# A change to a kernel

A Trainium2 kernel in raw Bass. Each change is traced through the code before it is run; then its result is given, and at the end why.

## The inputs

From the reference program:

~~~python
D_MODEL = 1024
BATCH = 1
SEQ = 512
DEPTH = 1
CHUNK = 64
Q_BLOCK = 128
PLE_DIM = 256
D_MIX = D_MODEL
D_ATTN = D_MIX // 2
D_CONV = D_MIX - D_ATTN
N_HEADS_A = 4
HEAD_DIM_V = D_ATTN // N_HEADS_A
HEAD_DIM_QK = HEAD_DIM_V // 2
CONV_WIDTH = 3
N_IN_PARTS = 8
D_IN = 4 * D_ATTN + 4 * D_CONV
EPS = 1e-6
SUBLN_EPS = 1e-5
DEPTH_2 = 2
N_MIXERS = 2
FOURIER_GROUPS = 4
FOURIER_GROUP_DIM = D_MODEL // FOURIER_GROUPS
RET_HEADS = 4
RET_QK_DIM = D_MODEL // RET_HEADS
RET_V_DIM = 2 * RET_QK_DIM
RET_CHUNK = 128
ROPE_BASE = 10000.0
D_FF = -(-8 * D_MODEL // (3 * 256)) * 256
_drawn_inputs = setup_inputs
def setup_inputs(seed=0):
    out = dict(first_inputs(seed))
    for name, value in second_inputs(seed + 1).items():
        if name != "x":
            out[name + "_2"] = value
    return out
def setup_inputs(seed=0):
    import zlib
    import numpy as np
    out = dict(_drawn_inputs(seed))
    spreads = {}
    factors = {'lambda_k1': 4.164,
     'lambda_q2': 4.39,
     'subln_gain': 6.354,
     'post_norm_gain': 4.275,
     'ple_norm_gain': 7.597,
     'b_ada_2': 5.312,
     'norm_mix_g_2': 44.333,
     'norm_ffn_g_2': 8.0,
     'final_norm_g_2': 8.049,
     'b_ada_final_2': 4.289}
    for name, (base, spread) in spreads.items():
        noise = np.random.default_rng([zlib.crc32(name.encode()), seed]).standard_normal(out[name].shape)
        drawn = base * np.exp(spread * noise) if base else spread * noise
        out[name] = __import__('jax').numpy.asarray(drawn.astype(out[name].dtype))
    for name, factor in factors.items():
        out[name] = (out[name] * factor).astype(out[name].dtype)
    return out
~~~

## The kernel

This version passes the check below. Parts that the changes do not touch are left out, as marked.

~~~python
import concourse.bass as bass
from concourse import mybir
from contextlib import ExitStack
P = 128
S = 512
D = 1024
KD = D // P
NH = 4
FF = 2816
FT = FF // P
NF = S // 2 + 2
HALF = (12, FT - 12)
TB = S // P
RING = 4
LAM_INIT = 0.2
# ... lines 16 to 21 stand in the diff
                  ("c", KD), ("b_ada", N_ADA * KD), ("mix", 2 * KD), ("ffn", 2 * KD), ("lam", 4 * 64),
                  ("slope", NH), ("ident", P)):
    COL[_name] = NCOL
    NCOL += _n
def gemm_order(K, M, ks=None, first_outer=True):
    ks = list(ks or range(K))
    out = []
    m0 = 0
    if first_outer:
        m0 = 4
        out += [(k, m) for k in ks[:-2] for m in range(4)]
        out += [(k, m) for m in range(4) for k in ks[-2:]]
    return out + [(k, m) for m in range(m0, M) for k in ks]
ATT_KS = (0, 1, 2, 4, 5, 6, 7, 3)
CH = {}
_c = 0
for _name, _n in (("body", 8 * NH), ("out", 8), ("ple", 2), ("gate", 8), ("dft1", 1), ("dft2", 4), ("fout", 8),
                  ("up0a", 24), ("down0a", 12), ("up0b", 20), ("down0b", 10),
                  ("ret", 12), ("retbody", 16 * (NH - 1)), ("retout", 4),
                  ("up1a", 24), ("down1a", 12), ("up1b", 20), ("down1b", 10)):
    CH[_name] = _c
    _c += _n
N_CHUNK = _c
TI = {}
_c = 0
for _name, _n in (("body", 8 * NH), ("out", 8), ("ple", 8), ("gate", 8), ("dft1", 8), ("dft2", 8), ("fout", 8),
                  ("up0a", 24), ("down0a", 8), ("up0b", 20), ("down0b", 8),
                  ("ret", 20), ("retbody", 28 * (NH - 1)), ("retout", 8),
                  ("up1a", 24), ("down1a", 8), ("up1b", 20), ("down1b", 8)):
    TI[_name] = _c
    _c += _n
AUX = {}
_c = 0
for _name, _n in (("pre", 1), ("body", 7 * NH), ("post", 1), ("ada4", 1), ("ple", 1), ("four", 1), ("ada5", 1),
                  ("ada6", 1), ("ffn0", 1), ("ada7", 1), ("ada", 6), ("rnorm", 1),
                  ("ret", NH), ("ffn1", 1), ("final", 1)):
    AUX[_name] = _c
    _c += _n
class At:
    def __init__(self, i=None, **per):
        self.i, self.per = i, per
    def __call__(self, kind, n):
        return n if self.i is None else self.i * self.per[kind] + n
class Head(At):
    def __call__(self, kind, n):
        ahead = self.per[kind] if kind in ("aux", "four", "three", "one", "sixteen") else 0
        return super().__call__(kind, n + ahead)
    def before(self):
        return At(self.i, **self.per)
def build(nc, W, ADA, XT, PT, COLS, DIST, ROPE, DECAY, OUT):
# ... lines 72 to 74 left out
    with ctx:
# ... lines 76 to 99 left out
        banks = ctx.enter_context(nc.psum_tensor("banks", [P, 8, 512], fp32))
        aux = banks[:, 7, :]
# ... lines 102 to 165 left out
            sem(n) for n in ("rot", "rot_hi", "rot_ready", "v_mean", "vv_hi", "v_ready", "gg_t", "pd", "pd_hi",
                             "y_sq", "y_qs", "y_r", "y_f", "y_hi", "y_ready"))
        out_done = sem("out_done")
        block = ctx.enter_context(nc.Block())
        NORMS = dict(pre=0, post=1, ple=2, four=3, ffn0=4, rnorm=5, ffn1=6, final=7)
        def col(name, n=0, k=1):
            return cols[:, COL[name] + n:COL[name] + n + k]
        def wait_tile(eng, at, t):
            eng.wait_ge(tile_ready, at("tile", t + 1))
        def read_out(ins, t):
            ins.then_inc(bank_read[t % 4], 1)
        def wait_read(eng, at, t):
            eng.wait_ge(bank_read[t % 4], at("bank", t // 4 + 1))
        flat = At()
        @block.sync
        def _(sp):
            def load_w(at, c, first=False):
                if not first:
                    sp.wait_ge(wlo, at("chunk", c - RING + 1))
                src = W[c] if at.i is None else W[bass.ds(at("chunk", c), 1), :, :].rearrange("a p n -> (a p) n")
                sp.dma_start(w_raw[:, c % RING, :], src).then_inc(raw_in[c % RING], 16)
            def load_ada(at, a, first=False):
                if not first:
                    sp.wait_ge(ada_sum, at("ada", a - ADA_RING + 1))
                src = ADA[a] if at.i is None else ADA[bass.ds(at("ada", a), 1), :, :].rearrange("a p n -> (a p) n")
                sp.dma_start(ada_raw[:, a % ADA_RING, :], src).then_inc(ada_in[a % ADA_RING], 16)
            for m in range(KD):
                sp.dma_start(X[:, m, :], XT[:, m, :]).then_inc(x_in[m], 16)
            pos = [0, 0]
            def load(at, k):
                load_w(at, pos[0], at.i is None and pos[0] < RING)
                pos[0] += 1
                for _ in range(k):
                    load_ada(at, pos[1], at.i is None and pos[1] < ADA_RING)
                    pos[1] += 1
            def straight(*steps):
                for k in steps:
                    load(flat, k)
            def turns(n, chunks, k):
                with sp.Fori(0, n) as i:
                    for _ in range(chunks):
                        load(At(i, chunk=chunks, ada=chunks * k), k)
                pos[0] += (n - 1) * chunks
                pos[1] += (n - 1) * chunks * k
            straight(*[0] * ADA_LAG, 1, 1, 1, 1)
            turns(9, 4, 1)
# ... lines 212 to 218 stand in the diff
            for m in range(KD):
                sp.wait_ge(x_done, m + 1)
                sp.dma_start(OUT[:, m, :], X[:, m, :]).then_inc(out_done, 16)
            sp.wait_ge(out_done, 16 * KD)
        @block.gpsimd
        def _(pool):
            def lo_part(at, c, first=False):
                pool.wait_ge(whi, at("chunk", c + 1))
                pool.tensor_tensor(w_lo[:, c % RING, :], w_raw[:, c % RING, :],
                                   w_hi[:, c % RING, :].bitcast(fp32), ALU.subtract).then_inc(wlo, 1)
            n = N_CHUNK // 4
            with pool.Fori(0, n) as i:
                at = At(i, chunk=4)
                for s in range(4):
                    lo_part(at, s)
            for c in range(4 * n, N_CHUNK):
                lo_part(flat, c)
        @block.scalar
        def _(act):
            act.dma_start(cols[:, :], COLS).then_inc(cols_in, 16)
            act.dma_start(dist, DIST).then_inc(dist_in, 16)
            def split_w(at, c, first=False):
                if c >= N_CHUNK:
                    return
                act.wait_ge(raw_in[c % RING], at("slot", 16 * (c // RING + 1)))
                if not first:
                    act.wait_ge(w_used, at("chunk", c - RING + 1))
                act.activation(w_hi[:, c % RING, :], w_raw[:, c % RING, :], ACT.Copy).then_inc(whi, 1)
            def square(at, v, m, src):
                if m >= 3:
                    act.wait_ge(sq_added, 6 * v + m - 2)
                dst = sqsum[:, :] if m == 0 else sq[:, m % 2, :]
                act.activation(dst, src, ACT.Square).then_inc(sq_ready, 1)
            def rsqrt(u, n, eps, done, at=flat):
                act.preload_act_table_set("natural_log_exp_and_others")
                act.wait_ge(aux_ready, at("aux", u + 1))
                act.activation(rinv[:, :], aux, ACT.Ln, bias=eps, scale=1.0 / n).then_inc(aux_free, 1)
                act.wait_ge(aux_free, at("aux", u + 1))
                act.activation(rinv[:, :], rinv[:, :], ACT.Exp, scale=-0.5).then_inc(done, 1)
            def norm_hi(v, shift, c=None, first_chunks=False, after=None):
                for m in range(KD):
                    if first_chunks and m in (1, 2, 3):
                        split_w(flat, m, True)
                    if m == 4 and c is not None:
                        split_w(flat, c)
                    act.wait_ge(h_ready, 8 * v + m + 1)
# ... lines 265 to 275 left out
            rsqrt(AUX["pre"], D, eps6, r_ready)
# ... lines 277 to 287 left out
            def weights_hi(at, b):
                n = (b + 1) * P
                act.wait_ge(aux_ready, at("aux", AUX["body"] + 1 + b + 1))
                act.activation(b_hi[:, 9 + b % 2, 0:n], aux[:, 0:n], ACT.Copy).then_inc(wt_hi, 1)
            with act.Fori(0, NH) as i:
                at = At(i, chunk=8, slot=32, tile=8, bank=2, aux=7, unit=4, one=1, two=2, eight=8)
# ... lines 294 to 302 left out
                act.wait_ge(aux_ready, at("aux", AUX["body"] + 1))
                act.activation(b_hi[:, 8, :], aux, ACT.Copy).then_inc(v_hi, 1)
# ... lines 305 to 326 left out
                rsqrt(AUX["body"] + 5, P, eps5, o_r, at)
# ... lines 328 to 348 left out
            for m in range(2):
                if m == 0:
                    rsqrt(AUX["post"], D, eps6, r_ready)
# ... lines 352 to 377 left out
            for n in range(8):
                if n not in (3, 7):
                    split_w(flat, c0 + n + 4)
                if n == 1:
                    rsqrt(AUX["ple"], D, eps6, r_ready)
# ... lines 383 to 391 left out
            rsqrt(AUX["four"], D, eps6, r_ready)
# ... lines 393 to 423 left out
            def up_body(at, c, t, j):
                for n in range(2):
                    split_w(at, c + 2 * n + 4)
                    wait_tile(act, at, t + 2 * n)
                    act.activation(T2[:, n, :], banks[:, (t + 2 * n) % 4, :], ACT.Tanh, scale=0.5).then_inc(hid_t, 1)
                    split_w(at, c + 2 * n + 5)
                    act.wait_ge(hid_f, at("hid", j + n + 1))
                    if at.i is None:
                        dst = b_hi[:, j % FT % HALF[0] + n, :]
                    else:
                        dst = b_hi[:, bass.ds(at("hid", j % FT % HALF[0] + n), 1), :].rearrange("p a s -> p (a s)")
                    act.activation(dst, HD[:, n, :], ACT.Copy, scale=0.5).then_inc(hid_hi, 1)
            def swiglu(layer, v):
                rsqrt(AUX[f"ffn{layer}"], D, eps6, r_ready)
                norm_hi(2 + 2 * layer, vector(6 * layer + 3), CH[f"up{layer}a"] + 3)
                for part, n_hid in zip("ab", HALF):
                    c, t = CH[f"up{layer}{part}"], TI[f"up{layer}{part}"]
                    j = layer * FT + (0 if part == "a" else HALF[0])
                    first = 1 if part == "a" else 0
                    if first:
                        up_body(flat, c, t, j)
                    with act.Fori(0, n_hid // 2 - first) as i:
                        at = At(i, chunk=4, slot=16, tile=4, hid=2)
                        up_body(at, c + 4 * first, t + 4 * first, j + 2 * first)
                    c, t = CH[f"down{layer}{part}"], TI[f"down{layer}{part}"]
                    for n in range(n_hid):
                        if part == "a" or n < n_hid - 1:
                            split_w(flat, c + n + 4)
                        if part == "b":
                            done = [m for m in range(KD) if down_last(n_hid, m) == n]
# ... lines 454 to 459 left out
            rsqrt(AUX["rnorm"], D, eps6, r_ready)
# ... lines 461 to 499 left out
            def group_norm(at, t, c, early):
# ... lines 501 to 508 left out
                rsqrt(AUX["ret"], 4 * P, eps6, y_r, at)
# ... lines 510 to 514 left out
            RB = dict(chunk=16, slot=64, tile=28, bank=7, aux=1, four=4, three=3, one=1)
# ... lines 516 to 519 left out
            with act.Fori(0, NH - 1) as i:
# ... lines 521 to 527 left out
            group_norm(At(NH - 1, **RB), t0 - 4, CH["retout"] + 3 - 16 * (NH - 1), False)
# ... lines 529 to 536 left out
            rsqrt(AUX["final"], D, eps6, r_ready)
# ... lines 538 to 541 left out
        def _(dve):
# ... lines 543 to 547 left out
            steps = [0]
            def ada(at=flat, k=1):
                for _ in range(k):
                    a = steps[0]
                    steps[0] += 1
                    f = a % KD
                    dve.wait_ge(ada_in[a % ADA_RING], at("adaslot", 16 * (a // ADA_RING + 1)))
                    src = ada_raw[:, a % ADA_RING, :]
                    if f == 0:
                        ins = dve.tensor_scalar(ada_acc[:, :], src, cact[:, 0:1], None, ALU.mult)
                    else:
                        dve.wait_ge(ada_sum, at("ada", a))
                        ins = dve.scalar_tensor_tensor(out=ada_acc[:, :], in0=src, scalar=cact[:, f:f + 1],
                                                       in1=ada_acc[:, :], op0=ALU.mult, op1=ALU.add)
                    ins.then_inc(ada_sum, 1)
            def ada_out(u, g, at=flat):
                dve.wait_ge(aux_ready, at("aux", u + 1))
                if at.i is None:
                    dst, b = mod[:, KD * g:KD * g + KD], col("b_ada", KD * g, KD)
                else:
                    dst = mod[:, bass.ds(at("eight", KD * g), KD)]
                    b = cols[:, bass.ds(at("eight", COL["b_ada"] + KD * g), KD)]
                dve.tensor_tensor(dst, aux[:, 0:KD], b, ALU.add).then_inc(aux_free, 1)
# ... lines 571 to 646 left out
            A0 = AUX["body"]
            def softmax_a(at, b):
# ... lines 649 to 654 left out
                dve.wait_ge(sc_read, at("eight", 2 * b + 2))
                link(dve.tensor_reduce(mx, SC[:, b % 2, :, 0:n], AX.X, ALU.max), at)
                dve.tensor_scalar(nmx, mx, -1.0, None, ALU.mult).then_inc(nm_ready, 1)
            def softmax_b(at, b):
                n = (b + 1) * P
                dve.wait_ge(ex_ready, at("eight", 2 * b + 2))
                link(dve.reciprocal(rrec, rsum), at)
                link(dve.tensor_scalar(c1[:, 0:1], rrec[:, 1:2], neglam, None, ALU.mult), at)
                if b >= 2:
                    dve.wait_ge(aux_ready, at("aux", A0 + 1 + b - 2 + 1))
# ... lines 665 to 667 left out
            def weights_lo(at, b):
                n = (b + 1) * P
                dve.wait_ge(wt_hi, at("unit", b + 1))
                dve.tensor_tensor(b_lo[:, 9 + b % 2, 0:n], aux[:, 0:n], b_hi[:, 9 + b % 2, 0:n].bitcast(fp32),
# ... lines 672 to 674 left out
            with dve.Fori(0, NH) as i:
                at = At(i, chunk=8, tile=8, bank=2, aux=7, unit=4, one=1, two=2, eight=8, link=per_link,
                        ada=8, adaslot=64)
                link(dve.tensor_scalar(bias, dist, cols[:, bass.ds(i + COL["slope"], 1)], None, ALU.mult), at)
                ada(at, 2)
                softmax_a(at, 0)
                ada(at, 1)
# ... lines 682 to 688 left out
                dve.tensor_tensor(b_lo[:, 8, :], aux, b_hi[:, 8, :].bitcast(fp32), ALU.subtract).then_inc(aux_free, 1)
# ... lines 690 to 708 left out
                ada(at, 1)
                weights_lo(at, 3)
                ada(at, 2)
# ... lines 712 to 722 left out
                ada(at, 2)
# ... lines 724 to 734 left out
                ada_out(A0 + 6, 0, at)
# ... lines 736 to 738 left out
            steps[0] = 8 * NH
# ... lines 740 to 744 left out
            for n in range(8):
                ada()
# ... lines 747 to 757 left out
            for m in range(KD):
# ... lines 759 to 769 left out
                if m == 2:
                    ada_out(AUX["ada4"], 4)
# ... lines 772 to 774 left out
            ada(k=4)
            dve.wait_ge(r_ready, 3)
            dve.wait_ge(aux_free, AUX["body"] + 7 * NH)
# ... lines 778 to 783 left out
            ada(k=2)
# ... lines 785 to 798 left out
            td = TI["dft1"]
            def z_group(g):
                for z in range(2 * g, 2 * g + 2):
                    dve.wait_ge(z_hi, z + 1)
                    read_out(dve.tensor_tensor(b_lo[:, z, :], banks[:, (td + z) % 4, :],
                                               b_hi[:, z, :].bitcast(fp32), ALU.subtract), td + z)
            norm_apply("four", 1, vector(0), lambda m: z_group((m - 3) // 2) if m in (3, 5, 7) else None)
            z_group(3)
            t0 = TI["dft2"]
            def fourier_lo(g):
                for n in range(2):
                    dve.wait_ge(f_hi, 2 * g + n + 1)
                    dve.tensor_tensor(a_lo[:, 2 * g + n, :], FM[:, 2 * (g % 2) + n, :],
                                      a_hi[:, 2 * g + n, :].bitcast(fp32), ALU.subtract).then_inc(f_ready, 1)
            ada(k=2)
            for g in range(NH):
                tz, tc = t0 + 2 * g, t0 + 2 * g + 1
                zs, flipped, cs = FU[:, 2 * (g % 2), :], FU[:, 2 * (g % 2) + 1, :], banks[:, tc % 4, :]
                A, B = FM[:, 2 * (g % 2), :], FM[:, 2 * (g % 2) + 1, :]
                low, mirrored, back = slice(0, S // 2 + 1), slice(S // 2 + 1, S), slice(S // 2 - 1, 0, -1)
                wait_read(dve, flat, tz)
                wait_tile(dve, flat, tc)
                if g >= 2:
                    dve.wait_ge(f_ready, 2 * (g - 1))
                dve.scalar_tensor_tensor(out=A[:, low], in0=zs[:, low], scalar=minus_but0, in1=cs[:, low],
                                         op0=ALU.mult, op1=ALU.add)
                dve.scalar_tensor_tensor(out=A[:, mirrored], in0=zs[:, back], scalar=but0, in1=cs[:, back],
                                         op0=ALU.mult, op1=ALU.add).then_inc(f_sum, 1)
                dve.scalar_tensor_tensor(out=B[:, low], in0=cs[:, low], scalar=but0, in1=zs[:, low],
                                         op0=ALU.mult, op1=ALU.add)
                read_out(dve.scalar_tensor_tensor(out=B[:, mirrored], in0=cs[:, back], scalar=but0,
                                                  in1=flipped[:, back], op0=ALU.mult, op1=ALU.add), tc)
                if g:
                    fourier_lo(g - 1)
                if g == 1:
                    ada_out(AUX["ada5"], 5)
                if 1 <= g < NH - 1:
                    ada(k=2)
            fourier_lo(NH - 1)
            t0 = TI["fout"]
            ada(k=4)
            ada_out(AUX["ada6"], 6)
            ada(k=4)
            for n in range(8):
                if n >= 3:
                    if n == 3:
# ... lines 845 to 851 stand in the diff
                    read_out(dve.scalar_tensor_tensor(out=SG[:, n, :], in0=T2[:, n, :], scalar=1.0,
                                                      in1=banks[:, g, :], op0=ALU.add, op1=ALU.mult), g)
                    wait_tile(dve, at, t + 2 * n + 1)
                    wait_read(dve, at, t + 2 * n)
                    dve.tensor_tensor(HD[:, n, :], SG[:, n, :], banks[:, u, :], ALU.mult).then_inc(hid_f, 1)
                    dve.wait_ge(hid_hi, at("hid", j + n + 1))
                    k = j % FT % HALF[0] + n
                    if at.i is None:
                        hi, lo = b_hi[:, k, :], b_lo[:, k, :]
                    else:
# ... lines 862 to 867 stand in the diff
                for part, n_hid in zip("ab", HALF):
# ... lines 869 to 889 stand in the diff
                            residual(flat, t + m, m, g0 + 5)
                    elif layer == 0:
                        dve.wait_ge(aux_free, AUX["ada"] + 6)
                        scale_columns(3, col("mix", KD, KD), 7)
                        residuals(t, range(KD), g0 + 5, v, "rnorm", 3)
                    else:
                        residuals(t, range(KD), g0 + 5, v)
            swiglu(0, 5, 2, True)
            norm_apply("rnorm", 3, vector(6))
            dve.wait_ge(rope_in, 16)
            def rotate(at, t):
                def rot_lo(n):
                    dve.wait_ge(rot_hi, at("four", n + 1))
                    dve.tensor_tensor(b_lo[:, n, :], RT[:, 1 + 2 * (n % 2), :], b_hi[:, n, :].bitcast(fp32),
                                      ALU.subtract).then_inc(rot_ready, 1)
                for n in range(2):
                    x1, x2 = KQ[:, 2 * n, :], KQ[:, 2 * n + 1, :]
                    wait_read(dve, at, t + 2 * n)
                    wait_read(dve, at, t + 2 * n + 1)
                    if n:
                        rot_lo(0)
                    dve.tensor_tensor(RT[:, 0, :], x1, COS, ALU.mult)
                    if n:
                        dve.wait_ge(rot_ready, at("four", 1))
                    link(dve.tensor_tensor(RT[:, 1, :], x2, SIN, ALU.mult), at)
                    dve.tensor_tensor(RT[:, 1, :], RT[:, 0, :], RT[:, 1, :], ALU.subtract).then_inc(rot, 1)
                    if n:
                        rot_lo(1)
                    dve.tensor_tensor(RT[:, 2, :], x1, SIN, ALU.mult)
                    if n:
                        dve.wait_ge(rot_ready, at("four", 2))
                    link(dve.tensor_tensor(RT[:, 3, :], x2, COS, ALU.mult), at)
                    dve.tensor_tensor(RT[:, 3, :], RT[:, 2, :], RT[:, 3, :], ALU.add).then_inc(rot, 1)
                rot_lo(2)
                rot_lo(3)
            def gate(at, n, tt):
                dve.wait_ge(gg_t, at("four", n + 1))
                read_out(dve.scalar_tensor_tensor(out=GG[:, n, :], in0=RT[:, n, :], scalar=1.0,
                                                  in1=banks[:, tt % 4, :], op0=ALU.add, op1=ALU.mult), tt)
            def head(at, t):
                for n in range(5):
                    if n < 4:
                        wait_read(dve, at, t + n)
                        dve.tensor_scalar(vmean[:, n:n + 1], vsum[:, n:n + 1], -1.0 / (4 * P), None,
                                          ALU.mult).then_inc(v_mean, 1)
                    if n:
                        dve.wait_ge(vv_hi, at("four", n))
                        dve.scalar_tensor_tensor(out=b_lo[:, 3 + n, :], in0=VR[:, (n - 1) % 2, :],
                                                 scalar=vmean[:, n - 1:n], in1=b_hi[:, 3 + n, :].bitcast(fp32),
                                                 op0=ALU.add, op1=ALU.subtract).then_inc(v_ready, 1)
# ... lines 940 to 984 left out
            PER = dict(tile=28, bank=7, aux=1, four=4, three=3, one=1, sixteen=16)
            first, t0 = TI["ret"], TI["retbody"]
            rotate(flat, first)
            head(flat, first + 4)
            per_link = 4 + 4
            base = linked[0]
            with dve.Fori(0, NH - 1) as i:
                at = Head(i, link=per_link, **PER)
                group_norm(At(i, link=per_link, **PER), t0 - 4)
# ... lines 994 to 999 left out
            group_norm(At(NH - 1, link=0, **PER), t0 - 4)
# ... lines 1001 to 1011 left out
        def _(pe):
            pos = [0, 0]
            def chunk_begins(at, width):
                c, q = pos
                slot = c % RING
                begins = q == 0
                if begins:
                    pe.wait_ge(wlo, at("chunk", c + 1))
                ap = slice(q * P, q * P + width)
                pos[1] += width // P
                if pos[1] == 8:
                    pos[0], pos[1] = c + 1, 0
                return begins and c > 0, w_hi[:, slot, ap], w_lo[:, slot, ap]
            def mul(at, bank, x_hi, x_lo, first, last, done=False):
                begins, hi, lo = chunk_begins(at, P)
                out = banks[:, bank, :]
                mm = pe.matmul(out, lo, x_hi, start=first, stop=False)
# ... lines 1029 to 1034 left out
            def wait_bank(at, t):
                if t >= 4:
                    pe.wait_ge(bank_read[t % 4], at("bank", t // 4))
            def gemm(at, t0, M, ks, rhs, ready=None, first_outer=True, hook=None, norm=None):
                seen, opened = set(), set()
                order = gemm_order(len(ks), M, ks, first_outer)
                n_of = {}
                if norm is not None:
                    pe.wait_ge(h_hi, KD * norm + 1)
                    x_hi, x_lo = rhs(ks[0])
                    his = []
                    for m in range(4):
                        wait_bank(at, t0 + m)
                        begins, hi, lo = chunk_begins(at, P)
                        mm = pe.matmul(banks[:, (t0 + m) % 4, :], lo, x_hi, start=True, stop=False)
                        if begins:
                            mm.then_inc(w_used, 1)
                        pe.matmul(banks[:, (t0 + m) % 4, :], hi, x_hi, start=False, stop=False)
                        his.append(hi)
                        opened.add(m)
                        n_of[m] = 1
                    ready(ks[0])
                    seen.add(ks[0])
                    for m in range(4):
                        pe.matmul(banks[:, (t0 + m) % 4, :], his[m], x_lo, start=False, stop=False)
                for n, (k, m) in enumerate(order):
                    if norm is not None and n < 4:
                        continue
                    if ready and k not in seen:
                        seen.add(k)
                        ready(k)
                    if m not in opened:
                        opened.add(m)
                        wait_bank(at, t0 + m)
                        n_of[m] = 0
                    hi, lo = rhs(k)
                    n_of[m] += 1
                    mul(at, (t0 + m) % 4, hi, lo, n_of[m] == 1, n_of[m] == len(ks), n_of[m] == len(ks))
                    if hook:
                        hook(n)
# ... lines 1075 to 1078 left out
            def stats(at, u):
                if u > 0:
                    pe.wait_ge(aux_free, at("aux", u))
                pe.matmul(aux, ones[:, :], sqsum[:, :], start=True, stop=True).then_inc(aux_ready, 1)
# ... lines 1083 to 1085 left out
            def norm_stats(v, name):
                pe.wait_ge(sq_added, 6 * v + 6)
                if AUX[name] > 0:
                    pe.wait_ge(aux_free, AUX[name])
                pe.matmul(aux, ones[:, :], sqsum[:, :], start=True, stop=False)
                pe.wait_ge(sq_ready, 8 * v + 8)
                pe.matmul(aux, ones[:, :], sq[:, 1, :], start=False, stop=True).then_inc(aux_ready, 1)
                if name not in ("post", "ple", "final"):
                    keep_warm(2 if name == "four" else 1)
            def ada_reduce(at, u, g):
                pe.wait_ge(ada_sum, at("ada", KD * (g + 1)))
                pe.wait_ge(aux_free, at("aux", u))
                for f in range(KD):
                    mm = pe.matmul(aux[:, f:f + 1], ada_acc[:, f * P:(f + 1) * P], ones[:, 0:1], start=True, stop=True)
                mm.then_inc(aux_ready, 1)
# ... lines 1101 to 1103 left out
            A0, t0 = AUX["body"], TI["body"]
            def scores(at, b):
# ... lines 1106 to 1109 left out
                else:
                    pe.wait_ge(sc_read, at("eight", 2 * b))
# ... lines 1112 to 1115 left out
            def transpose_v(at):
                wait_read(pe, at, t0 + 2)
                pe.wait_ge(aux_free, at("aux", A0))
                for s in range(TB):
                    mm = pe.transpose(aux[:, s * P:(s + 1) * P], VB[:, s * P:(s + 1) * P], ident)
                mm.then_inc(aux_ready, 1)
            def transpose_w(at, b):
                pe.wait_ge(w_ready, at("unit", b + 1))
                pe.wait_ge(aux_free, at("aux", A0 + 1 + b))
                for s in range(b + 1):
                    mm = pe.transpose(aux[:, s * P:(s + 1) * P], WT[:, b % 2, s * P:(s + 1) * P], ident)
                mm.then_inc(aux_ready, 1)
            def values(at, b):
                pe.wait_ge(aux_free, at("aux", A0 + 2 + b))
# ... lines 1130 to 1139 left out
            def body_head(at, n, hook=None):
                gemm(at, t0 + n, 1, range(KD), rhs_a, None, False, hook)
            def body_rest(at):
                scores(at, 1)
                transpose_v(at)
                gemm(at, t0 + 4, 1, range(KD), rhs_a, None, False)
                scores(at, 2)
                transpose_w(at, 0)
                gemm(at, t0 + 5, 1, range(KD), rhs_a, None, False)
# ... lines 1149 to 1151 left out
                gemm(at, t0 + 6, 1, range(KD), rhs_a, None, False)
# ... lines 1153 to 1158 left out
                gemm(at, t0 + 7, 1, range(KD), rhs_a, None, False, middle)
                values(at, 3)
            def body_tail(at, n):
# ... lines 1162 to 1164 left out
                if n == 7:
                    ada_reduce(at, A0 + 6, 0)
            per = dict(chunk=8, tile=8, bank=2, aux=7, unit=4, one=1, two=2, eight=8, ada=8)
            gemm(flat, t0, 4, range(KD), rhs_a, lambda k: pe.wait_ge(a_ready, k + 1), norm=0)
            scores(flat, 0)
            with pe.Fori(0, NH - 1) as i:
                at = At(i, **per)
# ... lines 1172 to 1181 left out
            last = At(NH - 1, **per)
            pos[0] = CH["body"] + 4
            body_rest(last)
            pos[0] = CH["out"]
# ... lines 1186 to 1188 left out
            gemm(flat, TI["out"], KD, ATT_KS, rhs_b, mix_wait, hook=lambda n: body_tail(last, n))
            pe.wait_ge(p_ready, 1)
            def gemm_e(t0):
                for m in range(KD):
# ... lines 1193 to 1197 left out
                    if m == 3:
                        ada_reduce(flat, AUX["ada4"], 4)
# ... lines 1200 to 1205 left out
            gemm(flat, TI["gate"], KD, range(KD), rhs_a, gate_wait, True, gate_hook)
# ... lines 1207 to 1226 left out
                        mm = pe.matmul(out, xh, wh, start=False, stop=(k == 1))
                    if tt % 2:
                        mm.then_inc(tile_ready, 1)
            td, t1 = t0, TI["dft2"]
            c0 = CH["dft2"]
            begun = set()
            def table(g, tt, cos):
                c = c0 + 2 * cos + tt // 2
                new, last = c not in begun, g == NH - 1 and tt % 2 == 0 and c > c0
                if new:
                    begun.add(c)
                    pe.wait_ge(wlo, c + 1)
                w = slice((tt % 2) * S, (tt % 2) * S + NF)
                return new and c == c0 or last, w_hi[:, c % RING, w], w_lo[:, c % RING, w]
            def token_sums(out, g, tt, cs, used, wh, wl):
                z, o = 2 * g + tt // 2, (tt % 2) * 2 * P
                Zh, Zl = (b[:, z, o + cs.start:o + cs.stop] for b in (b_hi, b_lo))
                mm = pe.matmul(out, Zh, wl, start=(tt == 0), stop=False)
                if used:
                    mm.then_inc(w_used, 1)
                pe.matmul(out, Zl, wh, start=False, stop=False)
                return pe.matmul(out, Zh, wh, start=False, stop=(tt == TB - 1))
            for g in range(NH):
                tz, tc = t1 + 2 * g, t1 + 2 * g + 1
                for n in range(2):
                    wait_read(pe, flat, td + 2 * g + n)
                wait_bank(flat, tz)
                sine, cosine = banks[:, tz % 4, 0:NF], banks[:, tc % 4, 0:NF]
                if g == 2:
                    ada_reduce(flat, AUX["ada5"], 5)
                for tt in range(TB):
                    token_sums(sine, g, tt, slice(P, 2 * P), *table(g, tt, 0))
                wait_bank(flat, tc)
                for tt in range(TB):
                    used, wh, wl = table(g, tt, 1)
                    mm = token_sums(sine[0:1, :], g, tt, slice(P, P + 1), used, wh, wl)
                    if tt == TB - 1:
                        mm.then_inc(tile_ready, 1)
                    mm = token_sums(cosine, g, tt, slice(0, P), False, wh, wl)
                mm.then_inc(tile_ready, 1)
            pos[0] = CH["fout"]
            gemm(flat, TI["fout"], KD, range(KD), rhs_a, lambda k: pe.wait_ge(f_ready, k + 1),
                 hook=lambda n: ada_reduce(flat, AUX["ada6"], 6) if n == 21 else None)
            norm_stats(4, "ffn0")
            def swiglu(layer, a_in, with_ada, v, name):
                for part, n_hid in zip("ab", HALF):
# ... lines 1273 to 1294 stand in the diff
                for k in range(KD):
                    for tt in range(TB):
                        if k == 0:
                            wait_bank(at, t0 + tt)
                        if tt == 0:
                            begins, wh, wl = chunk_begins(at, S)
                        c = slice(tt * P, (tt + 1) * P)
                        out = banks[:, (t0 + tt) % 4, :]
                        mm = pe.matmul(out, a_hi[:, k, c], wl, start=(k == 0), stop=False)
                        if begins and tt == 0:
                            mm.then_inc(w_used, 1)
                        pe.matmul(out, a_lo[:, k, c], wh, start=False, stop=False)
                        mm = pe.matmul(out, a_hi[:, k, c], wh, start=False, stop=(k == KD - 1))
                        if k == KD - 1:
                            mm.then_inc(tile_ready, 1)
            def group_stats(at):
                pe.wait_ge(y_qs, at("three", 3))
                stats(at, AUX["ret"])
            def head(at, t):
                token_major(at, t)
                t += 4
                for n in range(3):
                    gemm(at, t + n, 1, range(KD), rhs_a, None, False)
                t += 3
                for s in range(TB):
                    wait_bank(at, t + s)
                    if s == 0:
                        pe.wait_ge(rot_ready, at("four", 4))
                    out = banks[:, (t + s) % 4, :]
                    for d in range(2):
                        c = slice(s * P, (s + 1) * P)
                        pe.matmul(out, b_lo[:, d, c], b_hi[:, 2 + d, :], start=(d == 0), stop=False)
                        pe.matmul(out, b_hi[:, d, c], b_lo[:, 2 + d, :], start=False, stop=False)
                        mm = pe.matmul(out, b_hi[:, d, c], b_hi[:, 2 + d, :], start=False, stop=(d == 1))
                    mm.then_inc(tile_ready, 1)
                ts = t
                t += 4
                gemm(at, t, 1, range(KD), rhs_a, None, False)
                t += 1
                pe.wait_ge(v_ready, at("four", 4))
                for n in range(4):
                    wait_bank(at, t + n)
                    out = banks[:, (t + n) % 4, :]
                    for s in range(TB):
                        if n == 0:
                            wait_read(pe, at, ts + s)
# ... lines 1341 to 1345 left out
            gemm(flat, TI["ret"], 4, range(KD), rhs_a, lambda k: pe.wait_ge(a_ready, 3 * KD + k + 1),
                 norm=3)
            head(flat, TI["ret"] + 4)
            PER = dict(chunk=16, tile=28, bank=7, aux=1, four=4, three=3, one=1)
            t0 = TI["retbody"]
            with pe.Fori(0, NH - 1) as i:
                at, prev = Head(i, **PER), At(i, **PER)
                gemm(at, t0, 4, range(KD), rhs_a,
                     hook=lambda n: group_stats(prev) if n == 7 else None)
                gemm(at, t0 + 4, KD, range(4), lambda k: rhs_b(8 + k),
# ... lines 1356 to 1358 left out
            group_stats(At(NH - 1, **PER))
            keep_warm()
            pos[0] = CH["retout"]
            gemm(flat, TI["retout"], KD, range(4), lambda k: rhs_b(8 + k),
# ... lines 1363 to 1366 left out
def weight_stream(w_in, w_out, w_ple_proj, w_ple_gate, w_fourier_out, w_ret_in, w_ret_out, w_ffn_in, w_ffn_out, dfts):
# ... lines 1368 to 1372 left out
    def gemm(w, K, M, ks=None, first_outer=True, k0=0, cols=None):
        for k, m in gemm_order(K, M, ks, first_outer):
            tile(w, k0 + k, cols[m] if cols else m * P)
    for j in range(NH):
        gemm(w_in, KD, 8, None, j == 0, 0, [part * 512 + j * P for part in range(8)])
    gemm(w_out, KD, KD, ATT_KS)
    gemm(w_ple_proj, 2, KD, None, False)
    gemm(w_ple_gate, KD, KD)
# ... lines 1381 to 1384 left out
    gemm(w_fourier_out[fourier_rows], KD, KD)
    def swiglu(layer):
        k0 = 0
        for n_hid in HALF:
            for b in range(n_hid // 2):
                f = k0 + 2 * b
                cols = [f * P, FF + f * P, (f + 1) * P, FF + (f + 1) * P]
                gemm(w_ffn_in[layer], KD, 4, None, k0 == 0 and b == 0, 0, cols)
            gemm(w_ffn_out[layer], n_hid, KD, None, True, k0)
            k0 += n_hid
    swiglu(0)
    for h in range(NH + 1):
        if h < NH:
            gemm(w_ret_in, KD, 4, None, True, 0, [1024 + h * 256, 1024 + h * 256 + P, h * 256, h * 256 + P])
        if h:
            gemm(w_ret_out, 4, KD, None, True, 4 * (h - 1))
        if h < NH:
# ... lines 1402 to 1404 left out
            gemm(w_ret_in, KD, 4, None, False, 0, [4096 + h * 512 + n * P for n in range(4)])
# ... lines 1406 to 1431 left out
def kernel(**inputs):
# ... lines 1433 to 1446 left out
    ada = np.concatenate([groups(a["w_ada_2"][0]), groups(a["w_ada_2"][1]), groups(a["w_ada_final_2"])])
# ... lines 1448 to 1457 left out
    data = dict(W=stream, ADA=np.ascontiguousarray(ada), XT=tokens(a["x"][0]), PT=tokens(a["p"][0, 0]),
# ... lines 1459 to 1466 left out
~~~

## The check

Each version is built for the chip and then run in the instruction-level simulator with its race detector on. The run must end, and the outputs must be finite and agree with the reference within bounds. A version can fail by a data race, a semaphore race, a deadlock, NaN or inf, wrong values, a read of memory that it has not written, or a refusal by the build. The simulator fills memory that was never written with NaN and refuses most reads of bytes that still belong to an earlier tile. The race detector takes semaphore waits and drains, with what follows from them, as order. Queue order serves between TensorE's matmuls and transposes, except in the row-tile case below; on another engine it does not order a compute instruction's write after an earlier compute instruction's read, whatever the distance. It also counts as data races, when nothing orders them, two engines on one PSUM bank and 32-partition quadrant, reads included; two matmuls from different row tiles of one tiling mode into one bank and quadrant; and two Pool instructions in which different Q7 cores both read or both write the same 16 partitions, the cores being counted from each operand's start partition. A wait on an engine's compute instruction covers its earlier compute instructions. Most reads of SBUF or PSUM bytes last written under another tensor's name are refused, padding included.

## Change 1, to the kernel above

~~~diff
--- before.py
+++ after.py
@@ -16,6 +16,7 @@
 N_ADA = 14
 ADA_RING = 2
 ADA_LAG = 6
+ADA_LULL = 4
 COL = {}
 NCOL = 0
 for _name, _n in (("pre", KD), ("post", KD), ("ple", KD), ("final", KD), ("subln", 1), ("conv", 3 * NH),
@@ -212,7 +213,8 @@
             assert pos == [ADA_LAG + 5 * KD, 5 * KD]
             straight(2, 0, 1, 2, 1, 0, 1, 1, 0, 0)
             straight(1, 1, 2, 1, 1, 1, 1, 2, 2, 0, 0, 2, 2)
-            turns(6, 4, 2)
+            straight(*[0] * ADA_LULL)
+            turns(6 * KD // 4, 4, 1)
             turns((N_CHUNK - pos[0]) // 4, 4, 0)
             straight(*[0] * (N_CHUNK - pos[0]))
             assert pos == [N_CHUNK, N_ADA * KD], pos
@@ -845,7 +847,7 @@
                         dve.wait_ge(aux_free, AUX["ada5"] + 1)
                         scale_columns(2, col("ffn", 0, KD), 4)
                     residuals(t0, (0, 1, 2, 3) if n == 3 else (n,), 2, 4, "ffn0", 2)
-            def up_body(at, t, j):
+            def up_body(at, t, j, steps_of_ada=0):
                 for n in range(2):
                     dve.wait_ge(hid_t, at("hid", j + n + 1))
                     g, u = (t + 2 * n) % 4, (t + 2 * n + 1) % 4
@@ -862,6 +864,7 @@
                         hi, lo = (b[:, bass.ds(at("hid", k), 1), :].rearrange("p a s -> p (a s)") for b in (b_hi, b_lo))
                     read_out(dve.scalar_tensor_tensor(out=lo, in0=HD[:, n, :], scalar=0.5, in1=hi.bitcast(fp32),
                                                       op0=ALU.mult, op1=ALU.subtract), u)
+                    ada(at, steps_of_ada)
             def swiglu(layer, v, a_in, with_ada):
                 g0 = 6 * layer
                 norm_apply(f"ffn{layer}", a_in, vector(g0 + 3))
@@ -869,21 +872,33 @@
                     t = TI[f"up{layer}{part}"]
                     j = layer * FT + (0 if part == "a" else HALF[0])
                     first = 1 if part == "a" else 0
+                    u = AUX["ada7"] + (0 if first else 4)
+                    g = 7 + (0 if first else 4)
                     if first:
                         if with_ada:
                             ada(k=4)
-                            ada_out(AUX["ada7"], 7)
                         up_body(flat, t, j)
-                        if with_ada:
-                            ada(flat, 8)
-                    with dve.Fori(0, n_hid // 2 - first) as i:
-                        at = At(i, tile=4, bank=1, hid=2, ada=8, adaslot=64, aux=1, eight=8)
-                        up_body(at, t + 4 * first, j + 2 * first)
-                        if first and with_ada:
-                            ada_out(AUX["ada"], 8, at)
-                            ada(at, 8)
-                    if first and with_ada:
-                        ada_out(AUX["ada"] + 5, 13)
+                    if with_ada:
+                        n_pairs = (n_hid // 2 - first) // 2
+                        began = steps[0]
+                        with dve.Fori(0, n_pairs) as i:
+                            at = At(i, tile=8, bank=2, hid=4, ada=8, adaslot=64, aux=1, eight=8)
+                            ada_out(u, g, at)
+                            for half in range(2):
+                                k = first + half
+                                up_body(at, t + 4 * k, j + 2 * k, 2)
+                        steps[0] = began + 8 * n_pairs
+                        k = first + 2 * n_pairs
+                        ada_out(u + n_pairs, g + n_pairs)
+                        up_body(flat, t + 4 * k, j + 2 * k, 2 if first else 0)
+                        if first:
+                            ada(k=4)
+                            ada_out(u + 3, g + 3)
+                            ada(k=8)
+                    else:
+                        with dve.Fori(0, n_hid // 2 - first) as i:
+                            at = At(i, tile=4, bank=1, hid=2)
+                            up_body(at, t + 4 * first, j + 2 * first)
                     t = TI[f"down{layer}{part}"]
                     if part == "a":
                         for m in range(KD):
@@ -1273,22 +1288,35 @@
                     c, t = CH[f"up{layer}{part}"], TI[f"up{layer}{part}"]
                     assert pos[0] == c
                     first = 1 if part == "a" else 0
+                    u = AUX["ada7"] + (0 if first else 4)
+                    g = 7 + (0 if first else 4)
                     if first:
                         gemm(flat, t, 4, range(KD), rhs_a, lambda k: pe.wait_ge(a_ready, KD * a_in + k + 1),
-                             hook=lambda n: ada_reduce(flat, AUX["ada7"], 7) if n == 23 and with_ada else None,
                              norm=a_in)
-                    with pe.Fori(0, n_hid // 2 - first) as i:
-                        at = At(i, chunk=4, tile=4, bank=1, ada=8, aux=1)
-                        gemm(at, t + 4 * first, 4, range(KD), rhs_a, None, False)
-                        if first and with_ada:
-                            ada_reduce(at, AUX["ada"], 8)
+                    def with_reduce(at, n, more):
+                        if n == 12:
+                            ada_reduce(at, u + more, g + more)
+                    if with_ada:
+                        n_pairs = (n_hid // 2 - first) // 2
+                        with pe.Fori(0, n_pairs) as i:
+                            at = At(i, chunk=8, tile=8, bank=2, ada=8, aux=1)
+                            for half in range(2):
+                                gemm(at, t + 4 * (first + half), 4, range(KD), rhs_a, None, False,
+                                     None if half else lambda n: with_reduce(at, n, 0))
+                        pos[0] = c + 4 * (first + 2 * n_pairs)
+                        gemm(flat, t + 4 * (first + 2 * n_pairs), 4, range(KD), rhs_a, None, False,
+                             lambda n: with_reduce(flat, n, n_pairs))
+                    else:
+                        with pe.Fori(0, n_hid // 2 - first) as i:
+                            at = At(i, chunk=4, tile=4, bank=1)
+                            gemm(at, t + 4 * first, 4, range(KD), rhs_a, None, False)
                     pos[0] = CH[f"down{layer}{part}"]
                     base_t = TI[f"down{layer}{part}"]
-                    def last_ada(n):
+                    def tenth(n):
                         if n == 39:
-                            ada_reduce(flat, AUX["ada"] + 5, 13)
+                            ada_reduce(flat, u + 3, g + 3)
                     gemm(flat, base_t, KD, range(n_hid), rhs_b, lambda k: wait_read(pe, flat, t + 2 * k + 1),
-                         hook=last_ada if first and with_ada else None)
+                         hook=tenth if first and with_ada else None)
                 norm_stats(v, name)
             swiglu(0, 2, True, 5, "rnorm")
             def token_major(at, t0):
~~~

### Trace

**Step 1. The hunks.**
- Header: `ADA_LULL = 4`.
- Sync queue: `turns(6, 4, 2)` becomes four chunks with no ADA load, then `turns(12, 4, 1)`. Touches `w_raw`, `ada_raw`, `raw_in`, `ada_in`, and the waits on `wlo` and `ada_sum`.
- Vector `up_body`: new parameter, and `ada(at, steps_of_ada)` after each hidden tile.
- Vector `swiglu`: pairs of bodies per `Fori` trip, one `ada_out` per pair, a flat tail body, then in part a `ada(k=4)`, `ada_out(u + 3, g + 3)`, `ada(k=8)`. Touches `ada_acc`, `mod`, `aux_ready`, `aux_free`.
- TensorE `swiglu`: the same pairs, with `ada_reduce` hooked at n == 12 and, in part a's down product, at n == 39. Touches bank 7.

**Step 2. Loader totals.** The assert gives [46, 40]. The first `straight` has 10 chunks and 8 loads, giving [56, 48]. The second has 13 chunks and 16 loads, giving [69, 64]. The lull gives [73, 64], and 48 chunks with 48 loads give [121, 112]. 14 * 8 = 112, so the final assert holds. From here ADA step a is loaded directly after chunk a + 9.

**Step 3. Chunk and tile bases.** CH: out 32, ple 40, gate 42, dft1 50, dft2 51, fout 55, up0a 63, down0a 87, up0b 99, down0b 119. TI: up0a 80, down0a 104. All follow from the printed tables.

**Step 4. Do groups and steps match?** Part a has n_pairs = (6 - 1) // 2 = 2, so body 0, bodies 1 to 4, and tail 5. Part b has 5 // 2 = 2 pairs and a tail. Groups in part a are 7, 8 in the loop, 9 in the tail and 10 at n == 39. Part b has 11, 12, 13. Vector steps run 60 to 64 before body 0, 72 and 80 in the loop, 84 after the tail, 88, then 96; part b runs 104, 112. Each group has its eight steps before its reduce. AUX has ada7 plus ada's six, seven slots for seven reduces. Counts agree on both engines.

**Step 5. Loop strides.** For i = 1, half = 1 in part a: k = 2, tile t + 8 + 8 = t + 16, body 4, correct. `hid`: j + 4 + 4 = 8, correct. `bank=2` is 8 tiles over 4 banks. `adaslot=64` is four loads of 16 per slot. `steps[0] = began + 8 * n_pairs` restores the flat count. The hidden index reaches 11 in part a and 9 in part b, within 12. The `At` keywords cover each kind used: aux, eight, ada, adaslot, tile, bank, hid.

**Step 6. Is `ada_acc` overwritten while TensorE reads it?** Step f == 0 has no wait of its own. Each comes after an `ada_out`, whose `dve.wait_ge(aux_ready, at("aux", u + 1))` follows the reduce, and the reduce waited for `ada_sum`. This holds at steps 64, 72, 80, 88, 96 and 104.

**Step 7. Can the up bodies stall?** Loading chunk c needs `wlo >= c - 3`, so chunk c - 4 must be split. `split_w(c - 4)` needs `w_used >= c - 7`, so chunk c - 7 must have begun, since `w_used` equals the number of the latest begun chunk. Step a therefore needs chunk a + 2 begun. Body 1, first half: steps 64 and 65 need chunks 66 and 67 begun; gemm of body 1 starts at 67 and its tiles have already been consumed. Its second half: steps 66 and 67 need 68 and 69, both begun before tile t + 3 finishes. Body 5 ends with step 83, needing 85 of 83 to 86. On the scalar queue chunk a + 5 is split at most in the first half of the same body, before that half's `hid_f` wait. The bodies run.

`ada_out` of group 7 waits for n == 12 of body 1's gemm, in chunk 68, which is split in body 0. Its banks were read in body 0. This also completes, as do groups 8 and 9.

**Step 8. Group 10.** TensorE reaches n == 39 of the down gemm in chunk 87 + 4 = 91. It waits for `ada_sum >= 88`. Step 87 needs chunk 96 loaded, so chunk 92 split, so `w_used >= 89`. Chunk 91 has begun, so the reduce completes and `ada_out(u + 3, g + 3)` passes.

**Step 9. Then `ada(k=8)`, steps 88 to 95, which stand before the down tiles are read.** Step 88 needs `w_used >= 90`, step 89 needs 91, step 90 needs 92. What does step 91 need? It waits on `ada_in[1]` for 16 * 46 = 736. That load follows chunk 100, whose load waits for `wlo >= 97`. Chunk 96 must be split by `split_w(flat, c + n + 4)` at n = 5, which waits for `w_used >= 93`.

When does chunk 93 begin? It is the seventh chunk of the down product, so entries 48 to 55. `gemm_order(12, 8)` gives 10 * 4 = 40 entries, then 4 * 2 = 8 for m 0 to 3. Entry 48 is therefore the first of m = 4. There m is not in `opened`, so `wait_bank(at, t0 + m)` is executed before `mul`: tile 108, `bank_read[0] >= 27`, which needs tile 104 read.

**Step 10. Who reads tile 104?** The scalar queue in part a's down loop only splits. Pool has no PSUM access, as the Trainium skill's PSUM page says, and TensorE cannot read it. The reader is the vector loop `for m in range(KD):` with `residual(flat, t + m, m, g0 + 5)`, placed after `ada(k=8)`. The body of `residual` is left out, but its position alone is enough.

The cycle: vector step 91 waits for its ADA load. Sync waits at chunk 100 for Pool and scalar on chunk 96. Scalar waits for `w_used >= 93`. TensorE waits in `wait_bank` for tile 104. The vector queue would read tile 104 only after step 95. No arrival timing opens this, because every link is a fixed program position and a ring capacity.

**Step 11. Is the old schedule different at this place?** It loaded two ADA blocks per chunk from 69, so step 111 came with chunk 92. No vector step was tied to chunk 93 beginning. The new slower stream creates the tie.

**Step 12. Remaining places.** Layer 1 takes the `else` loops with unchanged strides, and `ada(at, 0)` does nothing. Group 13's `aux_free` count, `AUX["ada"] + 6`, still matches. Nothing there comes earlier than the stall.

**Step 13. Weighing.** No race or illegal operand was found before layer 0's first down product. The stall at ADA step 91 is met on every schedule. The forecast is a deadlock.

Verdict before the run: it deadlocks (chance of passing: 4 in 100).

### Result

The version deadlocked.

~~~text
DeadlockException: Deadlock detected!
simulate(): machine quiescent with 7 timeline(s) still parked — deadlock:
  Core 0: PE waits for ACT, ACT waits for PE.
  The program has branches, so an instruction said to be still to come may never run.
  Core 0: PE is stuck at I-6236 (EventSemaphore, just before kernel.py:1043): bank_read0 (Sem126) is 26 and must be >= 27. ACT I-1241 (Activation, kernel.py:469) would add 1, but comes 89 instructions after I-1071, where ACT is stuck; 27 more instructions would add to it.
  Core 0: ACT is stuck at I-1071 (Activation, kernel.py:248): w_used (Sem106) is 92 and must be >= 93. PE I-6237 (Matmult, kernel.py:1043) would add 1, but comes 1 instruction after I-6236, where PE is stuck; 93 more instructions would add to it.
  Core 0: SP is stuck at I-9133 (FusedRegOps, just before kernel.py:187): wlo (Sem105) is 96 and must be >= 97. PL I-424 (TensorTensor, kernel.py:229) adds 1 on each pass of its loop, and PL is stuck in that loop at I-424; 6 more instructions would add to it.
  Core 0: PL is stuck at I-424 (TensorTensor, kernel.py:229): whi (Sem104) is 96 and must be >= 97. ACT I-1071 (Activation, kernel.py:248) would add 1, but ACT is stuck at it; 82 more instructions would add to it.
  Core 0: DVE is stuck at I-2969 (EventSemaphore, just before kernel.py:562): ada_in1 (Sem108) is 720 and must be >= 736. SP I-307 (DMACopy, kernel.py:192) adds 16 on each pass of its loop, and SP is stuck in that loop at I-9133; 1 more instruction would add to it.
~~~

## Trying a fix

Steps 9 and 10 found it: DVE awaits step 91's `ada_in1` 736, SP `wlo` 97, Pool `whi` 97, ACT `w_used` 93, PE `bank_read0` 27. The missing read is DVE's residual; ACT I-1241 comes later. `ada(k=8)` must not precede all residuals, so each residual gets one step behind it.

~~~diff
--- before.py
+++ after.py
@@ -895,5 +895,4 @@
                             ada(k=4)
                             ada_out(u + 3, g + 3)
-                            ada(k=8)
                     else:
                         with dve.Fori(0, n_hid // 2 - first) as i:
@@ -904,4 +903,6 @@
                         for m in range(KD):
                             residual(flat, t + m, m, g0 + 5)
+                            if with_ada:
+                                ada()
                     elif layer == 0:
                         dve.wait_ge(aux_free, AUX["ada"] + 6)
~~~

Steps 88 to 95 need chunks 90 to 97 begun; their residuals follow tiles finished in chunks 92, 92, 92, 92, 94, 95, 97 and 98. Step 91 needs chunk 93, which the residual of tile 104 releases. All eight steps still precede group 11's reduce in chunk 100, and `ada_out(u + 3, g + 3)` still guards `ada_acc`. Part b's steps stay behind their chunks. The remaining risk is an unprinted detail of `residual` or a fault in part b not yet reached. Chance of passing: 88 in 100.

The patched version passed the check.

The run confirms that one step after each `residual` opens the cycle; the patched version was not run on a chip. It cures the fault: for every step but 91 the required chunk has begun when its residual ends. Step 91 follows a tile finished in chunk 92 and needs chunk 93, which may not have begun yet, but the earlier residual of tile 104 has ended the bank wait before it. It gives up running steps 88 to 90 before the tiles are read, though they need only chunks 90 to 92. "The missing read is DVE's residual" rests on a left-out body; the run agrees.

## Why change 1 failed

The rule is a capacity rule. A queue may not wait for an ADA load whose chunk can enter the ring only after TensorE has passed a bank wait, if the read that ends that wait stands later on the same queue. It follows from the code's program order and from `RING`.

In the passing kernel the load of step 111 stands behind that of chunk 92 and before any later chunk's; chunk 92 needs only chunk 85 begun, so no step depended on chunk 93.

The debugging page of the Trainium skill lists unsatisfiable semaphore waits as a cause of hangs, so a chip would hang too (not run).

The trace in hindsight. The forecast of a deadlock was right. Steps 9 and 10 decided it, and their values match the message. Step 10 names the reader of tile 104 although the body of `residual` is left out; the patched version, in which step 91 follows four `residual` calls, supports that reading. The first result also settles steps 7 and 8: TensorE stood at m = 4 and the Vector queue beyond the `ada_out` of group 10. The passing run covers part b's new loops as well.

To carry over. When a change slows or delays a side stream that shares a load queue with the weights, find for each consumer step the chunk that must have begun before its load. Then check that no bank read which that chunk waits for stands later on the consumer's own queue.
